# A change to a kernel

A Trainium2 kernel in raw Bass. Each change is traced through the code before it is run; then its result is given, and at the end why.

## The inputs

From the reference program:

~~~python
D_MODEL = 1024
BATCH = 1
SEQ = 512
DEPTH = 2
N_META = 16
MLA_HEADS = 8
Q_LORA = 384
KV_LORA = 256
QK_NOPE = 64
QK_ROPE = 32
V_HEAD = 64
ROPE_THETA = 10000.0
Q_BLOCK = 128
HG_HEADS = 4
HG_KDIM = 128
HG_VDIM = 128
HG_CHUNK = 64
D_FF = 2816
EPS = 1e-6
NEG_BIG = -1e30
F_MIN = 1e-20
MLA_WIDTH = MLA_HEADS * V_HEAD
HG_FWIDTH = HG_HEADS * HG_KDIM
HG_WIDTH = HG_HEADS * HG_VDIM
IN_SPLITS = (Q_LORA, KV_LORA, QK_ROPE, HG_FWIDTH, HG_FWIDTH, HG_WIDTH, HG_WIDTH, D_MODEL, D_MODEL)
D_IN = sum(IN_SPLITS)
DEPTH_2 = 1
SSM_WIDTH = D_MODEL // 2
SSM_GROUP = 16
SSM_GROUPS = SSM_WIDTH // SSM_GROUP
SSM_STATE = 64
N_HEADS = 8
HEAD_DIM = 64
ATTN_WIDTH = N_HEADS * HEAD_DIM
KV_DIM = HEAD_DIM
IDX_HEADS = 4
IDX_DIM = 64
INDEX_TOPK = 256
N_BRANCH = 2
D_FF_2 = -(-8 * D_MODEL // (3 * 256)) * 256
RMS_EPS = 1e-6
DT_MIN = 1e-3
DT_MAX = 1e-1
IN_SIZES = (SSM_WIDTH, ATTN_WIDTH, KV_DIM, KV_DIM, IDX_HEADS * IDX_DIM, IDX_DIM, IDX_HEADS, N_BRANCH * D_MODEL)
def setup_inputs(seed=0):
    out = dict(first_inputs(seed))
    for name, value in second_inputs(seed + 1).items():
        if name != "x":
            out[name + "_2"] = value
    return out
def setup_inputs(seed=0):
    import zlib
    import numpy as np
    out = dict(_drawn_inputs(seed))
    spreads = {}
    factors = {'ffn1_norm': 3.308,
     'mix_norm': 3.058,
     'q_norm': 8.0,
     'kv_norm': 8.0,
     'hg_lb_raw': 2.827,
     'hg_norm': 4.759,
     'ffn2_norm': 3.972,
     'norm1_g_2': 4.723,
     'A_re_2': 64.0,
     'A_im_2': 36.392,
     'log_dt_2': 36.976,
     'B_re_2': 51.296,
     'B_im_2': 51.168,
     'C_re_2': 51.352,
     'C_im_2': 51.816,
     'b_glu_2': 44.317,
     'q_norm_g_2': 8.0,
     'k_norm_g_2': 8.0,
     'idx_k_norm_g_2': 7.672,
     'norm2_g_2': 3.569}
    for name, (base, spread) in spreads.items():
        noise = np.random.default_rng([zlib.crc32(name.encode()), seed]).standard_normal(out[name].shape)
        drawn = base * np.exp(spread * noise) if base else spread * noise
        out[name] = __import__('jax').numpy.asarray(drawn.astype(out[name].dtype))
    for name, factor in factors.items():
        out[name] = (out[name] * factor).astype(out[name].dtype)
    return out
~~~

## The kernel

This version passes the check below. Parts that the changes do not touch are left out, as marked.

~~~python
from contextlib import ExitStack
import numpy as np
import concourse.bass as bass
from concourse import mybir
F32 = mybir.dt.float32
F32R = mybir.dt.float32r
I32 = mybir.dt.int32
ALU = mybir.AluOpType
ACT = mybir.ActivationFunctionType
AX = mybir.AxisListType.X
P = 128
D = 1024
KD = D // P
N_META, SEQ = 16, 512
T1 = N_META + SEQ
DEPTH = 2
EPS = 1e-6
HEADS = 8
NOPE, ROPE, VHEAD = 64, 32, 64
QLORA, KVLORA = 384, 256
KQ, KKV = QLORA // P, KVLORA // P
QK = NOPE + ROPE
HG = 4
# ... lines 24 to 26 left out
GRP, STATE, PCH = 32, 64, 16
CH = 8
NCH = SEQ // CH
# ... lines 30 to 34 left out
U_C = U_F1 + FFN_UNITS
U_UQ = U_C + KQ + KKV + 1
# ... lines 37 to 55 left out
LEVELS = 5 + 4 * 8
# ... lines 57 to 59 left out
TT1 = [(0, 16)] + [(16 + 128 * i, 128) for i in range(4)]
TT2 = [(128 * i, 128) for i in range(4)]
C_ID, C_CAUSAL, C_ROT, C_SWAP, C_BD, C_ONES = (128 * i for i in range(6))
# ... lines 63 to 72 left out
V_D, V_BG, V_QG, V_KG, V_IG = 92, 96, 100, 101, 102
NVEC = 104
# ... lines 75 to 82 left out
        self.eng, self.sem, self.base, self.count = eng, sem, 0, 0
# ... lines 84 to 87 left out
def build(nc, a, out):
    with ExitStack() as ctx:
# ... lines 90 to 105 left out
        ah = at("ah", [P, KD, T1], F32R)
        al = at("al", [P, KD, T1], F32R)
# ... lines 108 to 112 left out
        tmp = at("tmp", [P, 6 * T1])
        rstd = at("rstd", [P, T1])
        con = at("con", [P, NCONST])
        vec = at("vec", [P, NVEC])
# ... lines 117 to 135 left out
        R = at("R", [P, 13120])
# ... lines 137 to 140 left out
        ident, causal, rotm, swap, bd64, ones = (cc(o) for o in (C_ID, C_CAUSAL, C_ROT, C_SWAP, C_BD, C_ONES))
# ... lines 142 to 144 left out
        aux45 = ctx.enter_context(nc.psum_tensor("aux45", [P, 2, 512], F32))
        aux67 = ctx.enter_context(nc.psum_tensor("aux67", [P, 2, 512], F32))
        bank = [aux45[:, 0, :], aux45[:, 1, :], aux67[:, 0, :], aux67[:, 1, :]]
        raw_loaded = [ctx.enter_context(nc.semaphore(f"raw_loaded{i}")) for i in range(SPL)]
        h_in = [ctx.enter_context(nc.semaphore(f"h_in{m}")) for m in range(KD)]
# ... lines 150 to 156 stand in the diff
                  "y_done y_sb y_out y_in gl_in gl_act gl_sig gl_hi gl_ready "
                  "n2_sq n2_ss n2_rms n2_inv n2_done f_var pool_step coef_ok rel_done is_done rel_used negm_ok stored").split()}
        uscr = nc.dram_tensor("u_scratch", [SEQ, CH, NCH], F32, kind="Internal").ap()
        yscr = nc.dram_tensor("y_scratch", [SEQ, CH, NCH], F32, kind="Internal").ap()
# ... lines 161 to 165 left out
        def apart(eng):
            eng.sem_inc(S["apart"], 1)
# ... lines 168 to 173 left out
        GS, US, A32, SG, SQ, SQA = range(6)
        SQ2 = (SQ, GS)
        HSQ, HRMS = (SQ, SQA), (GS, SG)
# ... lines 177 to 179 left out
        qT = R[0:QK, 0:4224].rearrange("p (h t) -> p h t", h=HEADS)
        kT = R[0:QK, 4224:8448].rearrange("p (h t) -> p h t", h=HEADS)
        ckr = R[:, 4224:4224 + 5 * T1].rearrange("p (j t) -> p j t", j=5)
        vtok = R[:, 8448:11008].rearrange("p (c v) -> p c v", c=5)
# ... lines 184 to 186 left out
        vT = tmp[:, 0:4 * T1].rearrange("p (j t) -> p j t", j=4)
        vtok2 = R[:, 0:2560].rearrange("p (c v) -> p c v", c=5)
        attnT = R[:, 2560:3072].rearrange("p (h t) -> p h t", h=HG)
# ... lines 190 to 196 left out
        uT = R[:, 0:2048].rearrange("p (j t) -> p j t", j=4)
        q2 = R[:, 2048:4096].rearrange("p (j t) -> p j t", j=4)
        kk2 = R[:, 4096:4608]
        vtk = R[:, 4608:5120].rearrange("p (c v) -> p c v", c=4)
        vw = R[:, 5120:5632]
# ... lines 202 to 207 left out
        WW = [W, spare[:, 0:1024].rearrange("p (g k c) -> p g k c", g=8, k=CH)]
        EE = [E, R[:, 5120:6272].rearrange("p (g k c) -> p g k c", g=8, k=CH + 1)]
        bt = spare[:, 1024:2080]
        WT = R[:, 9344:10368].rearrange("p (g r) -> p g r", g=8)
# ... lines 212 to 220 left out
        yT = R[:, 7168:9216].rearrange("p (j t) -> p j t", j=4)
        glu = [R[:, 9216 + 512 * i:9728 + 512 * i] for i in range(3)]
        z_out = tmp[:, 2624:3136]
        relb = [ybuf, z_out]
        negq = [negr[:, 64 * i * (i + 1):64 * (i + 1) * (i + 2)] for i in range(4)]
        negm = [negt[:, 64 * i * (i + 1):64 * (i + 1) * (i + 2)] for i in range(4)]
        gates1 = gat[:, :].rearrange("p (m t) -> p m t", t=T1)
        gates2 = gat[:, 0:2 * KD * SEQ].rearrange("p (m t) -> p m t", t=SEQ)
# ... lines 229 to 241 stand in the diff
                self.sem = {}
                for s in "s_done max_done p_done pt_done pt_copied pv_done osb_ok".split():
# ... lines 244 to 257 left out
        def mask1(i, c0, c1):
            st, sz = TT1[i]
# ... lines 260 to 354 left out
            def tables(b):
                for tab, na, nb, xr, xi, kn in ((WW[b % 2], 0, 1, Dr, Di, CH), (EE[b % 2], 2, 3, Cr, Ci, CH + 1)):
                    for g0, n in ((0, 8),) if kn == CH else ((0, 4), (4, 4)):
                        sh = [P, n, kn, PCH]
                        gs = slice(8 * b + g0, 8 * b + g0 + n)
                        part, t = tab[:, g0:g0 + n], bt[:, 0:n * kn * PCH].rearrange("p (g k c) -> p g k c", g=n, k=kn)
                        pstep(nc.gpsimd.tensor_tensor(t, PT[:, nb, gs, 0:kn].unsqueeze(3).broadcast_to(sh),
                                                      xi[:, gs, :].unsqueeze(2).broadcast_to(sh), ALU.mult))
                        pstep(nc.gpsimd.tensor_tensor(part, PT[:, na, gs, 0:kn].unsqueeze(3).broadcast_to(sh),
                                                      xr[:, gs, :].unsqueeze(2).broadcast_to(sh), ALU.mult))
                        add = nc.gpsimd.tensor_tensor(part, part, t, ALU.add)
                        if g0 + n == 8:
                            add.then_inc(S["tab_ok"], 1)
                            tabs[0] += 1
                            pool.wait_ge(S["tab_ok"], tabs[0])
                        else:
                            pstep(add)
                        yield
# ... lines 373 to 396 left out
        def _(pe):
# ... lines 398 to 413 left out
            def norm_sum(t, T, pa=aux45):
                pe.wait_ge(S["x_ready"], t)
                for h in range(2):
                    mm = nc.tensor.matmul(pa[:, h, 0:T // 2], ones, tm(SQA)[:, h * (T // 2):(h + 1) * (T // 2)],
# ... lines 418 to 449 left out
            def attention(A, base, lhs_q, rhs_k, v_of, mask_of, between=None):
                tt, sm = A.tt, A.sem
                ctr = {"r": 0}
                def scores(n):
                    i, h = divmod(n, HEADS)
                    st, sz = tt[i]
                    K = st + sz
# ... lines 457 to 463 left out
                    for b, c0, c1 in parts:
                        mm = nc.tensor.matmul(b[0:sz, 0:c1 - c0], lhs_q(h, st, sz), rhs_k(h, c0, c1), start=True, stop=mask_of(i, c0, c1)[2] is None)
                        m0, m1, msk = mask_of(i, c0, c1)
                        if msk is not None:
                            mm = nc.tensor.matmul(b[0:sz, m0:m1], identr[:, :] if sz == P else ident[0:sz, 0:sz], msk, start=False, stop=True)
# ... lines 469 to 475 left out
                def turn(n):
                    i, h = divmod(n, HEADS)
                    st, sz = tt[i]
                    pe.wait_ge(sm["p_done"], base * A.n + n + 1)
                    apart(pe)
                    for step, chunks in A.rounds:
# ... lines 482 to 484 left out
                        for x, c in enumerate(chunks):
                            ks, kn = tt[c]
                            mm = nc.tensor.transpose(bank[2][0:kn, x * 128:x * 128 + sz], pbuf[n % 2][0:sz, ks:ks + kn], ident[0:sz, 0:sz])
                        mm.then_inc(sm["pt_done"], 1)
                def values(n):
                    i, h = divmod(n, HEADS)
                    st, sz = tt[i]
# ... lines 492 to 496 left out
                    for x in range(i + 1):
                        ks, kn = tt[x]
                        mm = nc.tensor.matmul(bank[3][0:sz, h * 64:h * 64 + 64], ptbuf[n % 2][0:kn, x, 0:sz], v_of(x, kn, h),
                                              start=(x == 0), stop=(x == i))
                    mm.then_inc(sm["pv_done"], 1)
                def turn_out(i):
                    st, sz = tt[i]
                    pe.wait_ge(sm["osb_ok"], base * len(tt) + i + 1)
                    round_free()
                    for j in range(4):
                        mm = nc.tensor.transpose(bank[2][:, j * 128:j * 128 + sz], osb[0:sz, j * 128:(j + 1) * 128], ident[0:sz, 0:sz])
                    mm.then_inc(sm["pt_done"], 1)
                scores(0)
                for n in range(A.n):
# ... lines 511 to 515 left out
                    if n >= 1:
                        values(n - 1)
                    if n >= 2 and (n - 2) % HEADS == HEADS - 1:
# ... lines 519 to 530 stand in the diff
            with pe.Fori(0, DEPTH) as l:
                xb = KD + l * TILES
                ffn(l, U_F1, l * 2, l * TILES, T1, xb)
# ... lines 534 to 541 left out
                for j in range(4):
                    gemm(l, U_UQ + j, KQ, (ah, al), th, ready=(lambda kk: (S["x_ready"], xb + KD + kk + 1)) if j == 0 else None)
                def rotate(u, pa=aux45, src=SG):
                    pe.wait_ge(S["evacuated"], U(l, u) + 1 + PAIRS)
                    for h in range(2):
                        mm = nc.tensor.matmul(pa[:, h, 0:th], rotm, tm(src)[:, h * th:(h + 1) * th], start=True, stop=True)
                    mm.then_inc(S["rot_done"], 1)
# ... lines 549 to 576 stand in the diff
                            if m == 0:
                                lt, rt, n = HK[:, h, st:st + sz], HQ[:, h, st:st + sz], sz
                            else:
# ... lines 580 to 588 stand in the diff
                        pe.wait_ge(S["o_evac"], l * 5 + i)
                    for h in range(HG):
                        mm = nc.tensor.transpose(bank[3][0:sz, h * 128:(h + 1) * 128], kh[:, h, 0:sz], ident)
                    mm.then_inc(S["kht_done"], 1)
                    pe.wait_ge(S["merged_lv"], l * LEVELS + lv)
                    for h in range(HG):
                        mm = nc.tensor.matmul(bank[2][:, h * 128:h * 128 + sz], vtok2[0:sz, i, h * 128:(h + 1) * 128],
                                              attnT[0:sz, h, 0:sz], start=True, stop=(i == 0))
                        if i > 0:
                            mm = nc.tensor.matmul(bank[2][:, h * 128:h * 128 + sz], Sst[:, h, :], qt[:, h, 0:sz],
                                                  start=False, stop=True)
                    mm.then_inc(S["o_done"], 1)
                    pe.wait_ge(S["kht_copied"], l * 5 + i + 1)
                    for h in range(HG):
                        mm = nc.tensor.matmul(bank[3][:, h * 128:(h + 1) * 128], khT[0:sz, h, :],
                                              vtok2[0:sz, i, h * 128:(h + 1) * 128], start=True, stop=True)
                    mm.then_inc(S["ds_done"], 1)
                def hg_sum(h):
# ... lines 607 to 609 left out
                    for x in range(2):
                        mm = nc.tensor.matmul((aux45, aux67)[h % 2][:, x, 0:th], ones, tm(HSQ[h % 2])[:, x * th:(x + 1) * th],
# ... lines 612 to 627 left out
            def norm2(j):
# ... lines 629 to 631 left out
                nc.tensor.matmul(bank[0], bd64, tm(SQ, SEQ), start=True, stop=True).then_inc(S["n2_ss"], 1)
            def index_scores(n):
                i, h = n // 4 + 1, n % 4
                st, sz = TT2[i]
# ... lines 636 to 640 left out
            for j in range(13 + EARLY):
# ... lines 642 to 645 left out
                    norm_sum(x2 + KD, SEQ)
                if 6 <= j < 11:
                    norm2(j - 6)
# ... lines 649 to 668 stand in the diff
                    mm = nc.tensor.matmul(bank[2 + g // 4][0:PCH, (g % 4) * 128:(g % 4 + 1) * 128], WW[b % 2][:, g, 0, :],
                                          EE[b % 2][:, g, 0:CH, :].rearrange("p k c -> p (k c)"), start=True, stop=True)
# ... lines 671 to 677 stand in the diff
                if b == 0:
                    pe.wait_ge(S["u_in"], 16 * CH)
                for g in range(8):
                    nc.tensor.matmul(bank[0][:, g * NCH:(g + 1) * NCH], WT[:, g, :], Uc[:, 8 * b + g, :], start=True, stop=True)
                for g in range(8):
                    nc.tensor.matmul(bank[1][0:64, g * NCH:(g + 1) * NCH], WT[:, g, 64:128], Uc[:, 8 * b + g, :], start=True, stop=True)
                    mm = nc.tensor.matmul(bank[1][64:128, g * NCH:(g + 1) * NCH], WT[:, g, 0:64], Uc[:, 8 * b + g, :], start=True, stop=True)
                mm.then_inc(S["x_done"], 1)
                gate2(EARLY + 2 * b + 1)
# ... lines 687 to 692 stand in the diff
                    nc.tensor.matmul(bank[3][:, g * NCH:(g + 1) * NCH], TO[:, g, :], Uc[:, 8 * b + g, :], start=True, stop=False)
                    mm = nc.tensor.matmul(bank[3][:, g * NCH:(g + 1) * NCH], EE[b % 2][:, g, 1:CH + 1, :].rearrange("p k c -> p (k c)"),
# ... lines 695 to 701 stand in the diff
                if PROJ_AT <= n < PROJ_AT + KD:
                    gemm(None, U_PROJ2 + n - PROJ_AT, 4, (ah[:, 4:8, :], al[:, 4:8, :]), th,
                         ready=(lambda kk: (S["yo_ready"], DEPTH * 8 + kk + 1)) if n == PROJ_AT else None)
            pe.wait_ge(S["y_sb"], 4)
            attention(at2, 0, lambda h, st, sz: q2[64 * (h % 2):64 * (h % 2) + 64, h // 2, st:st + sz],
# ... lines 707 to 712 left out
        def _(act):
            act.dma_start(vec[:, :], a["vectors"]).then_inc(S["params_in"], 16)
# ... lines 715 to 781 left out
            def gates_back(l, ub, T, dst, sets):
# ... lines 783 to 785 left out
                act.dma_start(dst, gscr[:, :, 0:T].rearrange("m p t -> p m t")).then_inc(S["gates_in"], 16)
            def merged(l, ub, T, m0):
                for m in range(KD):
# ... lines 789 to 794 stand in the diff
                    i, h = divmod(n, HEADS)
                    st, sz = tt[i]
                    K = st + sz
                    act.wait_ge(sm["max_done"], base * A.n + n + 1)
                    if n >= 2:
                        act.wait_ge(sm["pt_done"], base * (len(A.rounds) + len(tt)) + rounds_until(A, n - 2))
                    if K > 512:
                        src, dst = aux45[0:sz, :, 0:K // 2], pbuf[n % 2][0:sz, 0:K].rearrange("p (a t) -> p a t", a=2)
                    else:
                        src, dst = bank[n % 2][0:sz, 0:K], pbuf[n % 2][0:sz, 0:K]
# ... lines 805 to 818 left out
            act.wait_ge(S["cur_ok"], 1)
            nc.scalar.activation(lbt[:, 1, :], lbt[:, 1, :], ACT.Exp)
            nc.scalar.activation(lbt[:, 2, :], lbt[:, 2, :], ACT.Exp).then_inc(S["act_step"], 1)
            with act.Fori(0, DEPTH) as l:
                nb = 1 + l * NORMS
                act.wait_ge(S["cur_ok"], l + 2)
                ffn(l, U_F1, l * 2, T1, nb, lambda m: gcur[:, KD + m:KD + m + 1], residual)
                for j in range(KQ + KKV):
                    act.wait_ge(S["evacuated"], U(l, U_C + j) + 1 + PAIRS)
                    prep(ckr[:, j, :], pcur[:, j:j + 1], ah[:, j, :], T1)
                    ahead(l, U_C + j)
                rms(nb + 1, T1, QLORA, rstd_q, aux45, 1, QK ** -0.5)
# ... lines 831 to 836 stand in the diff
                    if n == HG_SILU:
                        act.wait_ge(S["evacuated"], U(l, U_HG + 8) + PAIRS)
# ... lines 839 to 841 left out
                    if n == HG_SIG:
                        act.wait_ge(S["evacuated"], U(l, U_HG + 12) + PAIRS)
                        for j in range(4):
# ... lines 845 to 850 stand in the diff
                    while g < 2 * KD and 2 * g + 3 < lv:
                        gate(l, U_GATE, g, T1, l)
                        g += 1
                    act.wait_ge(S["kht_done"], l * 5 + i + 1)
                    nc.scalar.activation(khT[0:sz, :, :], bank[3][0:sz, :].rearrange("p (h k) -> p h k", h=HG),
                                         ACT.Copy).then_inc(S["kht_copied"], 1)
                    act.wait_ge(S["o_done"], l * 5 + i + 1)
                    nc.scalar.activation(HQ[:, :, st:st + sz], bank[2].rearrange("p (h t) -> p h t", h=HG)[:, :, 0:sz],
                                         ACT.Copy, scale=128 ** -0.5).then_inc(S["o_evac"], 1)
# ... lines 860 to 911 left out
            for j in range(6):
                src = q2[:, j, :] if j < 4 else (kk2 if j == 4 else ki2)
# ... lines 914 to 939 left out
            for n in range(12):
                if n % 4 == 0:
                    gates(4 + n // 4, 5 + n // 4)
                K = 128 * (n // 4 + 2)
# ... lines 944 to 948 left out
            def rows_of_chunk(b):
                act.wait_ge(S["wt_done"], b + 1)
                for x in range(2):
                    ins = nc.scalar.activation(WT[:, 4 * x:4 * x + 4, :], bank[x].rearrange("p (g r) -> p g r", g=4), ACT.Copy)
                ins.then_inc(S["wt_copied"], 1)
            rows_of_chunk(0)
            for b in range(4):
# ... lines 956 to 962 left out
                for k in range(CH):
                    act.dma_start(TO[k * PCH:(k + 1) * PCH, :, (CH - 1 - k) * PCH:CH * PCH], MK[:, :, 0:(k + 1) * PCH]).then_inc(S["toep_in"], 16)
                gates(EARLY + 2 * b, EARLY + 2 * b + 2)
                act.wait_ge(S["y_done"], b + 1)
                if b >= 1:
                    act.wait_ge(S["y_out"], 16 * CH * b)
                nc.scalar.activation(ybuf[:, :], bank[3], ACT.Copy).then_inc(S["y_sb"], 1)
# ... lines 970 to 973 left out
                if b < 3:
                    rows_of_chunk(b + 1)
            for x in range(2):
                act.wait_ge(gate_stored[x], (DEPTH * KD + KD) * 16)
# ... lines 978 to 993 stand in the diff
                    nc.scalar.activation(glu[j % 3], glu[j % 3], ACT.Sigmoid, bias=vec[:, V_BG + j:V_BG + j + 1]).then_inc(S["gl_sig"], 1)
                    ahead(None, U_GLU + j)
                j = n - GLU_AT - 4
                if 0 <= j < 4:
                    act.wait_ge(S["gl_in"], 4 + j + 1)
                    nc.scalar.activation(ah[:, 4 + j, 0:SEQ], glu[j % 3], ACT.Copy).then_inc(S["gl_hi"], 1)
# ... lines 1000 to 1002 left out
            act.wait_ge(at2.sem["pt_copied"], len(at2.rounds) + len(TT2))
            for j in range(4):
                nc.scalar.activation(ah[:, j, 0:SEQ], oT[:, j, 0:SEQ], ACT.Copy).then_inc(S["oth"], 1)
# ... lines 1006 to 1010 left out
        def _(dve):
# ... lines 1012 to 1082 left out
            def attention(A, base, out_to, between=None):
# ... lines 1084 to 1086 left out
                def row_max(n):
                    i, h = divmod(n, HEADS)
                    st, sz = tt[i]
                    K = st + sz
                    dve.wait_ge(sm["s_done"], base * A.n + n + 1)
                    src = aux45[0:sz, :, 0:K // 2] if K > 512 else bank[n % 2][0:sz, 0:K]
                    v.tensor_reduce(nmx[0:sz, n:n + 1], src, mybir.AxisListType.XY if K > 512 else AX, ALU.max, negate=True).then_inc(sm["max_done"], 1)
                def copies(n):
                    i, h = divmod(n, HEADS)
                    st, sz = tt[i]
# ... lines 1097 to 1112 left out
                def normalise(i):
                    st, sz = tt[i]
                    dve.wait_ge(sm["pv_done"], base * A.n + (i + 1) * HEADS)
                    step(v.reciprocal(rinv[0:sz, i % 2, :], rsum[0:sz, i % 2, :]))
                    v.tensor_tensor(osb[0:sz, :].rearrange("p (h d) -> p h d", h=HEADS),
                                    bank[3][0:sz, :].rearrange("p (h d) -> p h d", h=HEADS),
                                    rinv[0:sz, i % 2, :].unsqueeze(2).broadcast_to([sz, HEADS, 64]), ALU.mult).then_inc(sm["osb_ok"], 1)
                def copy_out(i):
                    st, sz = tt[i]
                    ctr["r"] += 1
                    dve.wait_ge(sm["pt_done"], rbase + ctr["r"])
                    v.tensor_copy(out_to[:, :, st:st + sz], bank[2].rearrange("p (j t) -> p j t", j=4)[:, :, 0:sz]).then_inc(sm["pt_copied"], 1)
                    dve.wait_ge(sm["pt_copied"], rbase + ctr["r"])
                row_max(0)
                for n in range(A.n):
# ... lines 1128 to 1132 left out
                    if n >= 1 and (n - 1) % HEADS == HEADS - 1:
                        normalise((n - 1) // HEADS)
                    if n >= 2 and (n - 2) % HEADS == HEADS - 1:
# ... lines 1136 to 1145 stand in the diff
                    dve.wait_ge(S["x_ready"], m)
                prep(m, hT[:, m, :], vec[:, V_GAIN + m:V_GAIN + m + 1], xh[:, m, :], xl[:, m, :], T1, m == 0, SQ2[m % 2])
            inv_rms(0, T1, rstd)
            r0, r1 = (vec[:, V_LAYER + 10 * l + 5:V_LAYER + 10 * l + 9] for l in range(2))
            step(v.tensor_tensor(lbt[:, 0, :], r0, r1, ALU.max))
            v.tensor_tensor(lbt[:, 1, :], r0, lbt[:, 0, :], ALU.subtract)
            v.tensor_tensor(lbt[:, 2, :], r1, lbt[:, 0, :], ALU.subtract).then_inc(S["cur_ok"], 1)
            dve.wait_ge(S["act_step"], 1)
# ... lines 1154 to 1170 left out
            with dve.Fori(0, DEPTH) as l:
# ... lines 1172 to 1176 left out
                v.tensor_copy(gcur[:, 3 * KD:], gnx[:, bass.ds(l, 1), :].rearrange("p l n -> p (l n)")).then_inc(S["cur_ok"], 1)
# ... lines 1178 to 1186 left out
                def rope(n, dsts, pa=aux45, src=SG):
                    dve.wait_ge(S["rot_done"], 3 * l + n + 1)
                    v.tensor_tensor(tm(US), tm(src), con[:, C_COS:C_COS + T1], ALU.mult)
                    step(v.tensor_tensor(halves(tm(A32), th), pa[:, :, 0:th], halves(con[:, C_SIN:C_SIN + T1], th), ALU.mult))
                    for x, dst in enumerate(dsts):
                        ins = v.tensor_tensor(dst, tm(US)[32 * (x % 4):32 * (x % 4) + 32, :], tm(A32)[32 * (x % 4):32 * (x % 4) + 32, :], ALU.add)
                    step(ins)
                evac(l, U_C + 5, tm(SG), rstd[:, :], th)
                inv_rms(nb + 2, T1, rstd_kv)
                for j in range(4):
                    dve.wait_ge(S["gemm_done"], U(l, U_UQ + j) + 1 + SPL)
# ... lines 1198 to 1218 stand in the diff
                        evac(l, U_HG + q, hg_dst[q], rstd[:, :], th)
                    if HG_F <= n < HG_F + 4:
                        j = n - HG_F
                        dve.wait_ge(S["hg_act"], l * 12 + 8 + j + 1)
                        step(v.tensor_scalar(HF[:, j, :], HF[:, j, :], pcur[:, 9 + j:10 + j], pcur[:, 5 + j:6 + j], ALU.mult, ALU.add))
# ... lines 1224 to 1233 stand in the diff
                lv = 0
                for i, (st, sz) in enumerate(TT1):
                    nl = sz.bit_length()
                    def blk(x, m, st=st, sz=sz):
                        return x[:, :, st:st + sz].rearrange("p h (b m) -> p h b m", m=m)
                    def merge(m, n, sz=sz):
                        dve.wait_ge(S["lv_done"], l * LEVELS + n + 1)
                        if n >= 1:
                            dve.wait_ge(S["merged_lv"], l * LEVELS + n)
                        apart(dve)
                        dst = attnT[0:sz, :, 0:sz]
                        msk = mask_i[0:sz, m:m + 1, 0:sz]
                        src = bank[n % 2][0:sz, :].rearrange("p (h t) -> p h t", h=HG)
                        if m == 0:
                            v.copy_predicated(dst, msk.broadcast_to([sz, HG, sz]), src[:, :, 0:sz]).then_inc(S["merged_lv"], 1)
                        else:
                            hm = 1 << (m - 1)
                            nb_ = sz // (2 * hm)
                            v.copy_predicated(dst.rearrange("p h (b m) -> p h b m", m=2 * hm)[:, :, :, hm:],
                                              msk.rearrange("p o (b m) -> p o b m", m=2 * hm)[:, :, :, hm:].broadcast_to([sz, HG, nb_, hm]),
                                              src[:, :, 0:sz // 2].rearrange("p h (b m) -> p h b m", m=hm)).then_inc(S["merged_lv"], 1)
                    if i >= 1:
# ... lines 1256 to 1261 stand in the diff
                        hm = 1 << (m - 1)
                        fb = blk(HF, 2 * hm)
                        sb = blk(suf, 2 * hm, 0)
                        if m >= 3:
                            dve.wait_ge(S["lv_done"], l * LEVELS + lv - 1)
                        v.tensor_tensor(qd[m % 2][:, :, 0:sz // 2].rearrange("p h (b m) -> p h b m", m=hm), blk(HQ, 2 * hm)[:, :, :, hm:], fb[:, :, :, hm:], ALU.mult)
                        v.tensor_tensor(blk(kd[m % 2], 2 * hm, 0)[:, :, :, 0:hm], blk(HK, 2 * hm)[:, :, :, 0:hm], sb[:, :, :, 0:hm],
                                        ALU.mult).then_inc(S["kd_ready"], 1)
                        dve.wait_ge(S["kd_ready"], l * LEVELS + lv + 1)
# ... lines 1271 to 1279 left out
                    v.tensor_tensor(qt[:, :, 0:sz], HQ[:, :, st:st + sz], HF[:, :, st:st + sz], ALU.mult).then_inc(S["kq_ready"], 1)
# ... lines 1281 to 1401 left out
            def index_score(n):
                i, h = n // 4 + 1, n % 4
                K = 128 * (i + 1)
# ... lines 1405 to 1424 left out
            for j in range(13):
                evac(None, U_IN2 + j, dsts[j], rstd2[:, :], th)
                if j < KD:
                    hm = hT[:, j, N_META:T1]
                    v.scalar_tensor_tensor(hm, hm, vec[:, V_GAIN + 48 + j:V_GAIN + 49 + j], rstd1, ALU.mult, ALU.mult)
                if j in (2, 4, 5, 6):
                    next(pieces)
                if 7 <= j < 12:
                    norm2(j - 7)
# ... lines 1434 to 1441 stand in the diff
            for n in range(12):
# ... lines 1443 to 1449 stand in the diff
            gates(7, EARLY)
            pick(3)
            x1t, x2t = tmp[:, 1024:1536], tmp[:, 1536:2048]
            m8 = tmp[:, 2112:2624]
            cidx = con[:, C_CIDX:C_CIDX + NCH].unsqueeze(1).broadcast_to([P, 8, NCH])
            for b in range(4):
# ... lines 1456 to 1459 left out
                v.scalar_tensor_tensor(tmp[:, 0:512], tmp[:, 512:1024], -1.0, tmp[:, 512:1024], ALU.mult, ALU.max).then_inc(S["s5_pre"], 1)
# ... lines 1461 to 1474 left out
                dve.wait_ge(S["act_step"], 6 + b)
# ... lines 1476 to 1479 left out
                v.tensor_tensor_scan(z_out, m8, x1t, 0.0, ALU.mult, ALU.add).then_inc(S["z_ok"], 1)
# ... lines 1481 to 1484 left out
                step(v.tensor_tensor(x2t, bank[2], tmp[:, 512:1024], ALU.mult))
                if b >= 1:
                    dve.wait_ge(S["y_done"], b)
                v.tensor_tensor(S65[:, :, 1:NCH + 1], x1t.rearrange("p (g c) -> p g c", g=8), x2t.rearrange("p (g c) -> p g c", g=8),
                                ALU.subtract).then_inc(S["st_ok"], 1)
# ... lines 1490 to 1505 stand in the diff
                    v.tensor_tensor(al[:, 4 + j, 0:SEQ], glu[j % 3], ah[:, 4 + j, 0:SEQ].bitcast(F32), ALU.subtract).then_inc(S["yo_ready"], 1)
                j = n - GLU_AT - 1
                if 0 <= j < 4:
                    dve.wait_ge(S["gemm_done"], U(None, U_GLU + j) + 1 + SPL)
                    if j == 3:
                        dve.wait_ge(S["yo_ready"], DEPTH * 8 + 1)
                    v.tensor_copy(halves(glu[j % 3], th), psum_pair(U_GLU + j, th)).then_inc(S["evacuated"], 1)
                j = n - GLU_AT - 3
                if 0 <= j < 4:
                    dve.wait_ge(S["gl_sig"], j + 1)
                    v.tensor_tensor(glu[j % 3], uT[:, j, :], glu[j % 3], ALU.mult).then_inc(S["gl_in"], 1)
                m = n - PROJ_AT - 1
                if 0 <= m < KD:
                    if m == 0:
                        dve.wait_ge(S["gates_in"], DEPTH * 16 + 16)
# ... lines 1521 to 1546 left out
    for lv in range(8):
# ... lines 1548 to 1604 left out
~~~

## The check

Each version is built for the chip and then run in the instruction-level simulator with its race detector on. The run must end, and the outputs must be finite and agree with the reference within bounds. A version can fail by a data race, a semaphore race, a deadlock, NaN or inf, wrong values, a read of memory that it has not written, or a refusal by the build. The simulator fills memory that was never written with NaN and refuses most reads of bytes that still belong to an earlier tile. The race detector takes semaphore waits and drains, with what follows from them, as order. Queue order serves between TensorE's matmuls and transposes, except in the row-tile case below; on another engine it does not order a compute instruction's write after an earlier compute instruction's read, whatever the distance. It also counts as data races, when nothing orders them, two engines on one PSUM bank and 32-partition quadrant, reads included; two matmuls from different row tiles of one tiling mode into one bank and quadrant; and two Pool instructions in which different Q7 cores both read or both write the same 16 partitions, the cores being counted from each operand's start partition. A wait on an engine's compute instruction covers its earlier compute instructions. Most reads of SBUF or PSUM bytes last written under another tensor's name are refused, padding included.

## Change 1, to the kernel above

~~~diff
--- before.py
+++ after.py
@@ -150,7 +150,7 @@
         gate_stored = [ctx.enter_context(nc.semaphore(f"gate_stored{i}")) for i in range(2)]
         S = {n: ctx.enter_context(nc.semaphore(n)) for n in ("apart s5v_in gate_sig gates_in split_hi split_done gemm_done evacuated norm_act x_ready ss_done rms_done rstd_ok "
                   "silu_done a_done ahi_done a_ready sig_done m_done mhi_done m_ready consts_in params_in "
-                  "dve_step act_step cur_ok rot_done vt_done vt_copied "
+                  "dve_step act_step cur_ok rot_done kpe_ready kpe_copied vt_done vt_copied "
                   "hg_act s5_pre kd_ready lv_done merged_lv kq_ready kht_done kht_copied ds_done s_ready o_done o_evac "
                   "hgsq hgss hgrms yb_in ybhi yo_ready oth "
                   "u_perm u_out u_in s5_par tab_ok wt_done wt_copied mk_done mk_copied toep_in x_done z_ok zs_done st_ok "
@@ -229,13 +229,12 @@
         hgv = [gst[:, 0, :], gst[:, 1, :], negt[:, 0:T1], negt[:, T1:2 * T1]]
         HG_SILU, HG_SIG, HG_F = 23, 33, 35
         EARLY = 8
-        SKIP_AT, GLU_AT, PROJ_AT = 7, 9, 17
+        SKIP_AT, GLU_AT, PROJ_AT = 5, 11, 19
         def hg_units(n):
             return range(n * 16 // at1.n, (n + 1) * 16 // at1.n)
         pbuf = [tmp[:, i * T1:(i + 1) * T1] for i in range(2)]
         ptbuf = [tmp[:, 2 * T1 + i * 640:2 * T1 + (i + 1) * 640].rearrange("p (c t) -> p c t", c=5) for i in range(2)]
         osb = tmp[:, 2336:2848]
-        tiles_of = {0: TT1, 1: TT2}
         class Attn:
             def __init__(self, tt, name):
                 self.tt, self.n = tt, len(tt) * HEADS
@@ -519,12 +518,12 @@
                         turn_out((n - 2) // HEADS)
                 values(A.n - 1)
                 turn_out(len(tt) - 1)
-            def v_turns(src, count, nfeat, base):
-                for i, (st, sz) in enumerate(tiles_of[count]):
+            def v_turns(src, base):
+                for i, (st, sz) in enumerate(TT1):
                     r = base + i
                     if i >= 2:
                         pe.wait_ge(S["vt_copied"], r - 1)
-                    for j in range(nfeat):
+                    for j in range(4):
                         mm = nc.tensor.transpose(bank[2 + i % 2][0:sz, j * 128:(j + 1) * 128], src(j, st, sz), ident)
                     mm.then_inc(S["vt_done"], 1)
             pe.wait_ge(S["consts_in"], 16)
@@ -549,28 +548,31 @@
                 rotate(U_C + 5)
                 gemm(l, U_UQ + 4, KQ, (ah, al), th)
                 gemm(l, U_UQ + 5, KQ, (ah, al), th)
-                rotate(U_UQ + 4, aux45, GS)
                 for j in range(8):
                     if j == 1:
+                        rotate(U_UQ + 4, aux45, GS)
+                    if j == 2:
                         rotate(U_UQ + 5, aux67)
                     gemm(l, U_UKV + j, KKV, (ah[:, KQ:KQ + KKV, :], al[:, KQ:KQ + KKV, :]), th,
                          ready=(lambda kk: (S["x_ready"], xb + KD + KQ + kk + 1)) if j == 0 else None)
                 pe.wait_ge(S["evacuated"], U(l, U_HG) + PAIRS)
-                v_turns(lambda j, st, sz: vT[:, j, st:st + sz], 0, 4, l * 10)
+                v_turns(lambda j, st, sz: vT[:, j, st:st + sz], l * 10)
                 def hg_inputs(n):
                     for q in hg_units(n):
                         gemm(l, U_HG + q, KD, (xh, xl), th)
+                pe.wait_ge(S["kpe_copied"], l + 1)
                 pe.wait_ge(S["vt_copied"], l * 10 + 5)
                 attention(at1, l, lambda h, st, sz: qT[:, h, st:st + sz], lambda h, c0, c1: kT[:, h, c0:c1],
                           lambda x, kn, h: vtok[0:kn, x, h * 64:h * 64 + 64], mask1, hg_inputs)
                 pe.wait_ge(S["evacuated"], U(l, U_GATE) + PAIRS)
                 pe.wait_ge(at1.sem["pt_copied"], (l + 1) * (len(at1.rounds) + len(TT1)))
-                v_turns(lambda j, st, sz: hgv[j][:, st:st + sz], 0, 4, l * 10 + 5)
+                v_turns(lambda j, st, sz: hgv[j][:, st:st + sz], l * 10 + 5)
                 lv = 0
                 for i, (st, sz) in enumerate(TT1):
                     nl = sz.bit_length()
                     for m in range(nl):
-                        pe.wait_ge(S["kd_ready"], l * LEVELS + lv + 1)
+                        if m or i == 0:
+                            pe.wait_ge(S["kd_ready"], l * LEVELS + lv + 1)
                         if lv >= 2:
                             pe.wait_ge(S["merged_lv"], l * LEVELS + lv - 1)
                         for h in range(HG):
@@ -580,9 +582,11 @@
                                 lt, rt, n = kd[m % 2][:, h, 0:sz], qd[m % 2][:, h, 0:sz // 2], sz // 2
                             mm = nc.tensor.matmul(bank[lv % 2][0:sz, h * 128:h * 128 + n], lt, rt, start=True, stop=True)
                         mm.then_inc(S["lv_done"], 1)
-                        if lv % 2 == 1 and lv // 2 < 2 * KD:
+                        if lv == 0 or lv >= 3 and lv % 2 == 1 and lv // 2 < 2 * KD:
                             gemm(l, U_GATE + lv // 2, KD, (xh, xl), th)
                         lv += 1
+                    if i == 0:
+                        pe.wait_ge(S["vt_copied"], l * 10 + 10)
                     pe.wait_ge(S["kq_ready"], l * 5 + i + 1)
                     if i >= 1:
                         pe.wait_ge(S["s_ready"], l * 5 + i)
@@ -649,20 +653,23 @@
                 if j == 14:
                     norm2(5)
                 if j == 15:
-                    v_turns(lambda j, st, sz: vw[:, st:st + sz], 1, 1, DEPTH * 10)
+                    for i, (st, sz) in enumerate(TT2):
+                        mm = nc.tensor.transpose(bank[3][:, i * P:(i + 1) * P], vw[:, st:st + sz], ident)
+                    mm.then_inc(S["vt_done"], 1)
                 if j == 18:
                     pe.wait_ge(S["n2_done"], 6)
                 if 18 <= j < 21:
                     for x in range(4):
                         index_scores(4 * (j - 18) + x)
             pe.wait_ge(S["rel_done"], 12)
-            pe.wait_ge(S["vt_copied"], DEPTH * 10 + 4)
-            def tables(b):
+            pe.wait_ge(S["vt_copied"], DEPTH * 10 + 1)
+            def rows_of_chunk(b):
                 pe.wait_ge(S["tab_ok"], 2 * b + 2)
                 for g in range(8):
                     mm = nc.tensor.transpose(bank[g // 4][:, (g % 4) * 128:(g % 4 + 1) * 128],
                                              WW[b % 2][:, g, :, :].rearrange("p k c -> p (k c)"), ident)
                 mm.then_inc(S["wt_done"], 1)
+            def responses(b):
                 if b >= 1:
                     pe.wait_ge(S["y_sb"], b)
                 for g in range(8):
@@ -671,7 +678,8 @@
                 mm.then_inc(S["mk_done"], 1)
             def gate2(g):
                 gemm(None, U_GATE2 + g, KD, (xh, xl), th, t0=N_META)
-            tables(0)
+            rows_of_chunk(0)
+            responses(0)
             for b in range(4):
                 gate2(EARLY + 2 * b)
                 pe.wait_ge(S["wt_copied"], b + 1)
@@ -687,6 +695,8 @@
                 pe.wait_ge(S["mk_copied"], b + 1)
                 pe.wait_ge(S["z_ok"], b + 1)
                 nc.tensor.matmul(bank[2], swap, z_out, start=True, stop=True).then_inc(S["zs_done"], 1)
+                if b < 3:
+                    rows_of_chunk(b + 1)
                 pe.wait_ge(S["st_ok"], b + 1)
                 pe.wait_ge(S["toep_in"], 16 * CH * (b + 1))
                 for g in range(8):
@@ -695,7 +705,7 @@
                                           S65[:, g, 0:NCH], start=False, stop=True)
                 mm.then_inc(S["y_done"], 1)
                 if b < 3:
-                    tables(b + 1)
+                    responses(b + 1)
             def s5_out(n):
                 if GLU_AT <= n < GLU_AT + 4:
                     gemm(None, U_GLU + n - GLU_AT, 4, (ah, al), th, ready=(lambda kk: (S["gl_ready"], kk + 1)) if n == GLU_AT else None)
@@ -789,6 +799,10 @@
                     act.wait_ge(S["m_done"], m0 + m + 1)
                     nc.scalar.activation(mh[:, m, 0:T], tm(MB[m % 2], T), ACT.Copy).then_inc(S["mhi_done"], 1)
                     ahead(l, ub + m)
+            def v_copies(dst, base):
+                for i, (st, sz) in enumerate(TT1):
+                    act.wait_ge(S["vt_done"], base + i + 1)
+                    nc.scalar.activation(dst[0:sz, i, :], bank[2 + i % 2][0:sz, :], ACT.Copy).then_inc(S["vt_copied"], 1)
             def attention(A, base, between=None):
                 tt, sm = A.tt, A.sem
                 for n in range(A.n):
@@ -831,6 +845,10 @@
                 rms(nb + 2, T1, KVLORA, rstd_kv, aux67)
                 for j in range(1 + 6 + 8):
                     ahead(l, U_C + 5 + j)
+                    if j == 7:
+                        act.wait_ge(S["kpe_ready"], l + 1)
+                        nc.scalar.activation(kT[64:96, HEADS // 2:, :], kT[64:96, 0:HEADS // 2, :], ACT.Copy).then_inc(S["kpe_copied"], 1)
+                v_copies(vtok, l * 10)
                 def hg_inputs(n):
                     for q in hg_units(n):
                         ahead(l, U_HG + q)
@@ -845,6 +863,7 @@
                             nc.scalar.activation(HK[:, j, :], HF[:, j, :], ACT.Sigmoid, scale=-1.0)
                             nc.scalar.activation(HF[:, j, :], HF[:, j, :], ACT.Sigmoid).then_inc(S["hg_act"], 1)
                 attention(at1, l, hg_inputs)
+                v_copies(vtok2, l * 10 + 5)
                 lv = g = 0
                 for i, (st, sz) in enumerate(TT1):
                     lv += sz.bit_length()
@@ -978,16 +997,16 @@
             act.wait_ge(S["gemm_done"], U(None, U_GLU) + SPL)
             act.dma_start(gates2, gscr[:, :, 0:SEQ].rearrange("m p t -> p m t")).then_inc(S["gates_in"], 16)
             def s5_out(n):
-                if n == 2:
+                if n == 3:
                     act.wait_ge(S["y_out"], 16 * CH * 4)
                     for j in range(4):
                         act.dma_start(yT[:, j, :], yscr[j * P:(j + 1) * P].rearrange("f j c -> f (j c)")).then_inc(S["y_in"], 16)
-                if n == SKIP_AT:
-                    for j in range(4):
-                        act.wait_ge(S["gl_in"], j + 1)
-                        nc.scalar.activation(uT[:, j, :], uT[:, j, :], ACT.Gelu_apprx_tanh).then_inc(S["gl_act"], 1)
-                        act.wait_ge(S["gl_act"], 2 * j + 1)
-                        nc.scalar.activation(ah[:, j, 0:SEQ], uT[:, j, :], ACT.Copy).then_inc(S["gl_act"], 1)
+                j = n - SKIP_AT - 1
+                if 0 <= j < 4:
+                    act.wait_ge(S["gl_in"], j + 1)
+                    nc.scalar.activation(uT[:, j, :], uT[:, j, :], ACT.Gelu_apprx_tanh).then_inc(S["gl_act"], 1)
+                    act.wait_ge(S["gl_act"], 2 * j + 1)
+                    nc.scalar.activation(ah[:, j, 0:SEQ], uT[:, j, :], ACT.Copy).then_inc(S["gl_act"], 1)
                 j = n - GLU_AT - 2
                 if 0 <= j < 4:
                     act.wait_ge(S["evacuated"], U(None, U_GLU + j) + 1 + PAIRS)
@@ -1136,10 +1155,6 @@
                         copy_out((n - 2) // HEADS)
                 normalise(len(tt) - 1)
                 copy_out(len(tt) - 1)
-            def v_copies(dst, count, nfeat, base):
-                for i, (st, sz) in enumerate(tiles_of[count]):
-                    dve.wait_ge(S["vt_done"], base + i + 1)
-                    v.tensor_copy(dst[0:sz, i, 0:nfeat * 128], bank[2 + i % 2][0:sz, 0:nfeat * 128]).then_inc(S["vt_copied"], 1)
             dve.wait_ge(S["params_in"], 16)
             for m in range(KD):
                 if m >= 1:
@@ -1198,21 +1213,21 @@
                     v.tensor_tensor(halves(qT[0:64, 2 * j, :], th), psum_pair(U_UQ + j, th)[0:64], halves(rstd_q[0:64, :], th), ALU.mult)
                     v.tensor_tensor(halves(qT[0:64, 2 * j + 1, :], th), psum_pair(U_UQ + j, th)[64:128], halves(rstd_q[64:128, :], th),
                                     ALU.mult).then_inc(S["evacuated"], 1)
-                rope(0, [kT[64:96, h, :] for h in range(HEADS)])
+                rope(0, [kT[64:96, h, :] for h in range(HEADS // 2)])
+                dve.sem_inc(S["kpe_ready"], 1)
                 evac(l, U_UQ + 4, tm(GS), rstd_q, th)
                 evac(l, U_UQ + 5, tm(SG), rstd_q, th)
-                rope(1, [qT[64:96, x, :] for x in range(4)], aux45, GS)
                 for j in range(4):
                     dve.wait_ge(S["gemm_done"], U(l, U_UKV + j) + 1 + SPL)
                     v.tensor_tensor(halves(kT[0:64, 2 * j, :], th), psum_pair(U_UKV + j, th)[0:64], halves(rstd_kv[0:64, :], th), ALU.mult)
                     v.tensor_tensor(halves(kT[0:64, 2 * j + 1, :], th), psum_pair(U_UKV + j, th)[64:128], halves(rstd_kv[64:128, :], th),
                                     ALU.mult).then_inc(S["evacuated"], 1)
                     if j == 0:
+                        rope(1, [qT[64:96, x, :] for x in range(4)], aux45, GS)
+                    if j == 1:
                         rope(2, [qT[64:96, 4 + x, :] for x in range(4)], aux67)
                 for j in range(4):
                     evac(l, U_UKV + 4 + j, vT[:, j, :], rstd_kv, th)
-                v_copies(vtok, 0, 4, l * 10)
-                dve.wait_ge(S["vt_copied"], l * 10 + 5)
                 hg_dst = [x[:, j, :] for x in (HQ, HGT, HF) for j in range(4)] + hgv
                 def hg_inputs(n):
                     for q in hg_units(n):
@@ -1224,10 +1239,6 @@
                         v.tensor_scalar(HF[:, j, :], HF[:, j, :], 1e-20, None, ALU.max)
                         step(v.tensor_scalar(HK[:, j, :], HK[:, j, :], pcur[:, 9 + j:10 + j], None, ALU.mult))
                 attention(at1, l, oT, hg_inputs)
-                v_copies(vtok2, 0, 4, l * 10 + 5)
-                dve.wait_ge(S["vt_copied"], l * 10 + 10)
-                v.memset(attnT[:, :, :], 0.0)
-                step(v.memset(tmp[:, 0:2048], 0.0))
                 def due(lv):
                     if lv >= 3 and lv % 2 == 1 and lv // 2 - 1 < 2 * KD:
                         gate(l, U_GATE, lv // 2 - 1, T1, l, rstd[:, :])
@@ -1256,6 +1267,9 @@
                         dve.wait_ge(S["o_done"], l * 5 + i)
                     v.memset(suf[:, :, 0:sz], 1.0).then_inc(S["kd_ready"], 1)
                     dve.wait_ge(S["kd_ready"], l * LEVELS + lv + 1)
+                    if i == 0:
+                        v.memset(attnT[:, :, :], 0.0)
+                        step(v.memset(tmp[:, 0:2048], 0.0))
                     due(lv)
                     lv += 1
                     for m in range(1, nl):
@@ -1434,8 +1448,9 @@
             gates(0, 2)
             norm2(5)
             next(pieces)
-            v_copies(vtk, 1, 1, DEPTH * 10)
-            dve.wait_ge(S["vt_copied"], DEPTH * 10 + 4)
+            dve.wait_ge(S["vt_done"], DEPTH * 10 + 1)
+            v.tensor_copy(vtk[:, :, :], bank[3].rearrange("p (c v) -> p c v", c=len(TT2))).then_inc(S["vt_copied"], 1)
+            dve.wait_ge(S["vt_copied"], DEPTH * 10 + 1)
             gates(2, 4)
             next(pieces)
             v.tensor_copy(negq[0], causal).then_inc(S["negm_ok"], 1)
@@ -1443,7 +1458,7 @@
                 if n % 4 == 0:
                     gates(4 + n // 4, 5 + n // 4)
                 index_score(n)
-                if n == 1:
+                if n == 3:
                     next(pieces, None)
                 if n >= 4 and n % 2 == 1:
                     pick(1)
@@ -1490,16 +1505,17 @@
                 dve.wait_ge(S["st_ok"], b + 1)
             def s5_out(n):
                 pick(1)
-                if n == SKIP_AT:
-                    dve.wait_ge(S["y_in"], 64)
-                    for j in range(4):
-                        uv = uT[:, j, :].rearrange("p (c j) -> p j c", j=CH)
-                        v.scalar_tensor_tensor(uv, uv, vec[:, V_D + j:V_D + j + 1], yT[:, j, :].rearrange("p (j c) -> p j c", j=CH),
-                                               ALU.mult, ALU.add).then_inc(S["gl_in"], 1)
-                if n == SKIP_AT + 1:
-                    for j in range(4):
-                        dve.wait_ge(S["gl_act"], 2 * j + 2)
-                        v.tensor_tensor(al[:, j, 0:SEQ], uT[:, j, :], ah[:, j, 0:SEQ].bitcast(F32), ALU.subtract).then_inc(S["gl_ready"], 1)
+                j = n - SKIP_AT
+                if 0 <= j < 4:
+                    if j == 0:
+                        dve.wait_ge(S["y_in"], 64)
+                    uv = uT[:, j, :].rearrange("p (c j) -> p j c", j=CH)
+                    v.scalar_tensor_tensor(uv, uv, vec[:, V_D + j:V_D + j + 1], yT[:, j, :].rearrange("p (j c) -> p j c", j=CH),
+                                           ALU.mult, ALU.add).then_inc(S["gl_in"], 1)
+                j = n - SKIP_AT - 2
+                if 0 <= j < 4:
+                    dve.wait_ge(S["gl_act"], 2 * j + 2)
+                    v.tensor_tensor(al[:, j, 0:SEQ], uT[:, j, :], ah[:, j, 0:SEQ].bitcast(F32), ALU.subtract).then_inc(S["gl_ready"], 1)
                 j = n - GLU_AT - 4
                 if 0 <= j < 4:
                     dve.wait_ge(S["gl_hi"], j + 1)
~~~

### Trace

1. The hunks, in order.
- Semaphores `kpe_ready` and `kpe_copied` are added.
- `SKIP_AT, GLU_AT, PROJ_AT` go from 7, 9, 17 to 5, 11, 19. `tiles_of` goes.
- PE `v_turns` becomes TT1 only, four features, banks 2 and 3.
- PE `rotate(U_UQ + 4)` moves behind UKV 0 and `rotate(U_UQ + 5)` behind UKV 1. A `kpe_copied` wait precedes attention.
- PE skips `kd_ready` at m=0 for i>=1. Gate unit 0 moves from lv 1 to lv 0. A `vt_copied` wait of `l * 10 + 10` is added at i=0.
- The second block's V transposes all go to `bank[3]`, with one increment.
- S5 `tables` is split, and `rows_of_chunk(b+1)` moves before `st_ok`.
- ACT gains `v_copies` twice and a kT copy. Its `y_in` loads move to n=3, and its GELU is spread over turns.
- DVE loses `v_copies`, copies rope 0 to four heads, moves rope 1 and 2, moves two memsets, copies vtk once, runs a piece at n=3 and spreads the skip.

2. Is kT complete and ordered? `rope(0, ...)` writes heads 0 to 3 on partitions 64:96 and ends in `step(ins)`; then comes `dve.sem_inc(S["kpe_ready"], 1)`. A bare increment after an engine instruction would be unsafe: the Trainium skill's PSUM page says a sequencer increment does not signal completion. `step` is the kernel's wait-on-own-increment helper, so the increment follows completion. Its body is left out. ACT waits `l + 1` and copies [32, 4, 528] into heads 4 to 7, columns 6336 to 8447 of R. PE waits `kpe_copied` at `l + 1` before the scores. Values agree, since all heads share the rotated key.

3. Does that copy hit `ckr[:, 4]`, columns 6336 to 6863? ACT read it in `prep`. DVE reached rope 0 only after `inv_rms(nb + 2, ...)`, which needs ACT's later rms, and ACT then waits on DVE. The write follows the read through semaphores. DVE's UKV evacuations use partitions 0:64, so they are disjoint.

4. Can ACT's wait at j=7 block progress? j=7 follows `ahead` for U_C+12, which is UKV 0. DVE needs UQ 0 to 3 and rotation 0, all before that unit on PE. No cycle.

5. The moved rotations. PE: UQ4, UQ5, UKV0, rotation 1 (aux45, GS), UKV1, rotation 2 (aux67, SG), UKV2. DVE: UQ4 into GS, UQ5 into SG, UKV0, rope 1, UKV1, rope 2, UKV2. With two pairs, UKV1 needs UQ5 evacuated and UKV2 needs UKV0, both available. `rot_done` targets are 3l+1, 3l+2, 3l+3 in the same order. Rope 1 touches US, A32 and GS, and vT is written only after rope 2. Closed.

6. ACT `v_copies(vtok, l * 10)`: PE waits `evacuated` through UKV 7, hence past rope 2's read of aux67, and then writes banks 2 and 3. For i=2, r-1 = l*10+1, copy 0; for i=4, l*10+3, copy 2. ACT reads 512 columns, all written by four transposes. ACT may read PSUM. PE waits for l*10+5 before attention.

7. DVE no longer waits for those copies. Which tmp writes could catch PE reading vT? ACT writes pbuf after its own `vt_done` waits. DVE ptbuf copies follow `pt_done`. `row_max(0)` waits on a score that PE issued after all vT transposes. Ordered.

8. `v_copies(vtok2, l * 10 + 5)`: R 0:2560 lay under qT, whose readers precede `vt_done` on PE. DVE then runs ahead: suf, attnT (2560:3072), tmp 0:2048. attnT does not overlap vtok2. Last readers of qT, pbuf and ptbuf precede the final `turn_out`, which DVE's `copy_out` awaited. Does suf overlie `gst` or `negt`, still read by PE? Its definition is left out; the visible lines show no overlap. DVE's first merge waits `lv_done`, after all v_turns, so anything later is ordered.

9. Level 0 at i=0: `kd_ready` now comes before the memsets, but PE reads only HK and HQ there. At m=1 PE waits lv+1 = 2, which DVE gives after `step(v.memset(tmp[:, 0:2048], 0.0))`. The first merge into attnT also follows. Zeroing holds.

10. Level 0 at i>=1, no `kd_ready`: i=1 has lv=5. HK and HQ were finished before i=0's waits. Bank 1 was last used at lv 3; the wait `lv - 1` = 4 covers levels 0 to 3. ACT's `o_evac` writes HQ in the previous tile's columns. Later `kd_ready` waits ask for higher totals. Safe.

11. Gate units: lv 0 gives 0, lv 3 gives 1, lv 5 gives 2; none repeats. DVE evacuates unit 0 in `due(3)`. `gst`, being hgv, is overwritten only after this gemm, which follows v_turns. Before bank 3 transposes and vtok2 reads, PE waits l*10+10, and ACT reaches that without PE's later work.

12. Second V: four transposes fill bank 3 columns 0, 128, 256, 384; vtk takes `(c v)` with c=4. Count is 20+1 = 21. Are increments by ACT and then DVE a semaphore race? PE waited for 20 before issuing `vt_done` 21, and DVE waits for 21. They are ordered. Bank 3 was already used at this point by tile 1, and fewer banks are live afterwards.

13. S5 rows: PE writes banks 0 and 1 for b+1 after `z_ok` b+1. The scan takes x1t, formed from x products, so DVE's reads should precede it; lines 1461 to 1484 are partly left out, and the visible later PSUM read is `bank[2]`. WT copying follows `wt_done`, after PE's WT reads. PE then needs `tab_ok` 2b+4: at b=0, four. Tables are double-buffered (`WW[b % 2]`, `EE[b % 2]`), so chunk 1 need not await chunk 0's y, and chunk 2 needs only chunk 0's, given earlier. The Pool driver is left out. `responses(b+1)` stays after y, with `y_sb` b+1 and `st_ok` protecting banks 3 and 2.

14. s5_out: ACT issues y loads at n=3; DVE waits 64 at n=5 and gives `gl_in` 1 to 4 at n=5..8. ACT takes them at 6..9, making `gl_act` 2j+1 and 2j+2. DVE takes 2j+2 at 7..10. PE GLU starts at 11 with `gl_ready`. The one-turn lag matches SKIP to SKIP+1 earlier. `gl_in` 5 to 8 come at n=14..17. The last yo_ready step is n=18, before 19; the last projection evacuation is n=27, within 32 turns.

15. The piece at n=3 runs before any `pick`, which starts at n=5, and between the same two `gates` calls. Its body is left out; nothing visible waits for it earlier.

16. Weighing: no fault found. The riskiest access is PE's write of banks 0 and 1 for chunk b+1 while DVE works on chunk b, closed by `pe.wait_ge(S["z_ok"], b + 1)`. Next is the DVE work before v_turns ends, closed for later writes by the first merge's `lv_done` wait. Remaining doubt sits in the omitted suf address and Pool driver. The version is expected to pass.

Verdict before the run: it passes the check (chance of passing: 80 in 100).

### Result

The version passed the check.

## Why change 1 passed

A near version failed with a data race:

~~~text
PsumBankConflict: PSUM bank conflict (core 0): PE WRITE(aux67) and the earlier Activation READ(aux67) both use PSUM bank 7, partitions 0-31, and nothing orders them: the earlier instruction is Activation instruction #276 and engine PE is only synchronized with Activation instructions through #275.
Prior Instruction I-16112 : ACT Activation wait:S[vt_done]>=R[Activation_tmp_16109] out=[dt.float32@R_84_set+1536:[[13120, 128], [1, 512]]] in=[dt.float32@aux67_set+512:[[1024, 128], [1, 512]], 0, 1, 0] func=ActivationFunctionType.Copy  update:S[vt_copied]++1
[cut]
~~~

From that version to this one:

~~~diff
--- before.py
+++ after.py
@@ -586,4 +586,6 @@
                             gemm(l, U_GATE + lv // 2, KD, (xh, xl), th)
                         lv += 1
+                    if i == 0:
+                        pe.wait_ge(S["vt_copied"], l * 10 + 10)
                     pe.wait_ge(S["kq_ready"], l * 5 + i + 1)
                     if i >= 1:
~~~

The easiest place to break is the second V turn. `v_copies(vtok2, l * 10 + 5)` now runs on ACT and reads `bank[2 + i % 2]`. Inside `v_turns` PE waits only for `r - 1`; its last such wait, at i=4, is l*10+8. That covers copies 0 to 2 and leaves copies 3 and 4 open.

PE next writes bank 3 at tile 0, in the `kh` transposes to `bank[3][0:sz, ...]`. The near version reached them with no further `vt_copied` wait. Its message shows an ACT copy from `aux67_set+512`, which is `bank[3]`, to `R_84_set+1536`, which is chunk 3 of `vtok2` (3 × 512). PE is synchronized only through #275, and the copy is #276, which fits copy 2 being the last one covered. The printed part of the message does not name the PE instruction; the tile 0 `kh` transpose is likely.

The old kernel was safe because DVE made the copies and waited for l*10+10 before its first `kd_ready`, which PE awaited. Here `pe.wait_ge(S["vt_copied"], l * 10 + 10)` at i=0 covers all five copies, before bank 3 and bank 2 are rewritten and before PE reads `vtok2`.

The deciding rule is the check's: two engines on one PSUM bank and quadrant must be ordered, reads included. The message reports its breach, and the Trainium skill's PSUM page describes the same collision as a hardware error.

The trace in hindsight. Step 11 decided it: before the bank 3 transposes and `vtok2` reads "PE waits l*10+10". It named the line without counting that `v_turns` alone reaches only l*10+8. Step 16 ranked banks 0 and 1 in S5 as riskiest; the near run shows that bank 3 was the one a missing line exposed. 

Steps resting on left-out lines or a guess include step 2 (the body of `step`), step 5 (`PAIRS` taken as two), step 8 (where `suf` lies), step 11 (later writes of `gst`), step 13 (the last DVE reads of banks 0 and 1, the Pool driver) and step 15 (the piece's body). The pass settles these doubts for the check only; the chip was not run.

To carry over. When PSUM evacuation moves to another engine, recount which copies the double-buffer waits cover, and check that the producer waits for the remaining ones before it next writes those banks, since a wait the old engine made may have been the only order.
